# A change to a kernel

A Trainium2 kernel in raw Bass. Each change is traced through the code before it is run; then its result is given, and at the end why.

## The inputs

From the reference program:

~~~python
D_MODEL = 1024
BATCH = 1
SEQ = 1024
DEPTH = 1
DEC_BATCH = 8
DEC_SEQ = 16
PAST_LEN = 128
CHUNK = 64
N_META = 16
QBLOCK = 128
H_A = 4
DK_A = 32
DV_A = 64
GATE_RANK = 16
GATE_TAU = 16.0
H_B = 4
DH_B = 64
CONV_W = 4
H_C = 8
HKV_C = 2
DH_C = 64
H_IDX = 4
D_IDX = 32
TOPK_KEYS = 256
N_EXPERTS = 16
N_GROUPS = 4
TOPK_GROUPS = 1
TOP_K = 2
D_EXPERT = 256
W_A = H_A * DV_A
W_B = H_B * DH_B
W_C = H_C * DH_C
D_MIX = W_A + W_B + W_C
LN_EPS = 1e-5
ALPHA = (2 * DEPTH) ** 0.25
BETA = (8 * DEPTH) ** -0.25
_SPLITS = (
    ('a_q', H_A * DK_A), ('a_k', H_A * DK_A), ('a_v', W_A), ('a_g', GATE_RANK), ('a_r', W_A),
    ('b_qk', 2 * W_B), ('b_v', W_B), ('b_i', H_B), ('b_f', H_B), ('b_o', W_B),
    ('c_q', W_C), ('c_k', HKV_C * DH_C), ('c_v', HKV_C * DH_C),
    ('c_qi', H_IDX * D_IDX), ('c_w', H_IDX), ('c_ki', D_IDX),
)
D_IN = sum(n for _, n in _SPLITS)
kernel_name = 'hybrid_gla_mlstm_dsa_moe_stream_step'
~~~

The reference program's inputs, by name, type and shape:

~~~text
x_prompt: float32 [1, 1024, 1024]
x_sample: float32 [8, 16, 1024]
cache_k: float32 [1, 8, 128, 2, 64]
cache_v: float32 [1, 8, 128, 2, 64]
cache_kidx: float32 [1, 8, 128, 32]
state_gla: float32 [1, 8, 4, 32, 64]
state_mlstm_c: float32 [1, 8, 4, 64, 64]
state_mlstm_n: float32 [1, 8, 4, 64]
state_mlstm_m: float32 [1, 8, 4]
state_conv: float32 [1, 8, 3, 512]
meta_tokens: float32 [16, 1024]
ln_in_g: float32 [1024]
ln_in_b: float32 [1024]
w_in: float32 [1, 1024, 2748]
b_in: float32 [1, 2748]
w_gla_gate: float32 [1, 16, 128]
b_gla_gate: float32 [1, 128]
g_gla_norm: float32 [1, 256]
conv_w: float32 [1, 4, 512]
conv_b: float32 [1, 512]
b_forget: float32 [1, 4]
g_mlstm_norm: float32 [1, 256]
w_out: float32 [1, 1024, 1024]
ln1_g: float32 [1, 1024]
ln1_b: float32 [1, 1024]
w_router: float32 [1024, 16]
b_router: float32 [16]
w_gate: float32 [1, 16, 1024, 256]
w_up: float32 [1, 16, 1024, 256]
w_down: float32 [1, 16, 256, 1024]
ln2_g: float32 [1, 1024]
ln2_b: float32 [1, 1024]
~~~

## The kernel

This version passes the check below. Parts that the changes do not touch are left out, as marked.

~~~python
from contextlib import ExitStack
import concourse.bass as bass
import numpy as np
from concourse import mybir
F32 = mybir.dt.float32
I32 = mybir.dt.int32
U32 = mybir.dt.uint32
BF16 = mybir.dt.bfloat16
ALU = mybir.AluOpType
ACT = mybir.ActivationFunctionType
AX = mybir.AxisListType
ds = bass.ds
P = 128
D = 1024
KD = D // P
SEQ, NSEQ, SLEN, META = 1024, 8, 16, 16
NT = SEQ // P
SAMPLE = NT
MT = NT + 1
TOK = SEQ + NSEQ * SLEN
TT = TOK // P
ALL = TOK + META
PROMPT = META + SEQ
# ... lines 24 to 26 left out
HC, KVC, DHC = 8, 2, 64
HI, DI = 4, 32
# ... lines 29 to 35 left out
AV, AR, BV, BO, CV, CK, CI, CW = 0, 256, 512, 768, 1024, 1152, 1280, 1312
TM, TG = 1320, 440
F_QI, F_KI, F_AQ, F_AK, F_BQ, F_BK, F_CQ, F_CK, F_MISC = 0, 1, 2, 3, 4, 6, 8, 12, 13
FM = 14
# ... lines 40 to 49 left out
    def __init__(self, eng, sem, base=0):
        self.eng, self.sem, self.base, self.k = eng, sem, base, 0
    def link(self, ins):
        self.k += 1
        ins.then_inc(self.sem, 1)
        self.eng.wait_ge(self.sem, self.base + self.k)
# ... lines 56 to 69 left out
def cols(m, name):
    a, b = CONSTS[name]
    return m.const[:, a:b]
class Bump:
    def __init__(self, m, tag, start, end):
        self.m, self.tag, self.o, self.end = m, tag, start, end
    def __call__(self, name, shape, dtype=F32):
        n = int(np.prod(shape[1:])) * 4
        at = self.o
        self.o = at + (n + 31) // 32 * 32
        assert self.o <= self.end, (self.tag, name, self.o - self.end)
        return self.m.at(self.tag + name, shape, at, dtype)
def over(ap, shape):
    return ap.broadcast_to(shape)
def phase_norm_in(nc, m, d):
    with ExitStack() as ctx:
        sem = Semaphores(nc, "p1_")
        al = Bump(m, "p1_", m.FMO + F_AQ * ALL * 4, m.HTO)
        m.wtm, m.btm = al("wtm", [P, KD, TM]), al("btm", [P, TM])
        m.own_o = al.o
        al = Bump(m, "p1_", m.SCR, m.END)
        gb, x, h0 = al("gb", [P, 2, D]), al("x", [P, 3, D]), al("h0", [P, 3, D])
        stats, mv = al("stats", [P, 3, 2, 6]), al("mv", [P, 3, 4])
        pT = [ctx.enter_context(nc.psum_tensor(f"p1_T{i}", [P, 4, P], F32)) for i in range(4)]
        gb_in, consts_in, w_in = sem("gb_in"), sem("consts_in"), sem("w_in")
        x_in, h0_out = [sem(f"x_in{i}") for i in range(3)], [sem(f"h0_out{i}") for i in range(3)]
        dve_own, act_own, scaled = sem("dve_own"), sem("act_own"), sem("scaled")
        var_ready, rstd_ready, xn_ready, h0_ready = sem("var_ready"), sem("rstd_ready"), sem("xn_ready"), sem("h0_ready")
        turned, hT_copied = sem("turned"), sem("hT_copied")
        ctx.enter_context(sem)
        with nc.Block() as block:
# ... lines 101 to 173 left out
                def copy(r, u, rows=P):
                    t = 3 * r + u
                    dst = m.hT[:, :, ds(META + t * P, P)] if rows == P else m.hT[:, :, 0:META]
                    act.wait_ge(h0_ready, t + 1)
                    if rows == P:
                        act.dma_start(m.h0_dram[ds(t * P, P), :], h0[:, u, :]).then_inc(h0_out[u], 16)
                    for b in range(2):
                        act.wait_ge(turned, 2 * t + b + 1)
                        nc.scalar.copy(dst[:, 4 * b:4 * b + 4, :], pT[b][:, :, 0:rows]).then_inc(hT_copied, 1)
# ... lines 183 to 199 left out
            def _(pe):
                pe.wait_ge(consts_in, 16)
                def turn(r, u, rows=P):
                    t = 3 * r + u
                    pe.wait_ge(h0_ready, t + 1)
                    for b in range(2):
                        if not isinstance(r, int) or r or u:
                            pe.wait_ge(hT_copied, 2 * t - 1 + b)
                        for k in range(4):
                            mm = nc.tensor.transpose(pT[b][:, k, 0:rows], h0[0:rows, u, (4 * b + k) * P:(4 * b + k + 1) * P],
                                                     cols(m, "ident")[0:rows, 0:rows])
                        mm.then_inc(turned, 1)
# ... lines 212 to 217 left out
SK = 2 * P
NK = [META + P * (t + 1) for t in range(NT)] + [SK]
KEY_AT = [sum(NK[:t]) for t in range(TT + 1)]
LATE = (NT - 2, NT - 1)
EXTRA = 4
SCORE_AT = [sum(NK[s] for s in range(t) if (s in LATE) == (t in LATE)) for t in range(TT)] + [
    sum(NK[t] for t in range(TT) if t not in LATE) + EXTRA]
# ... lines 225 to 230 left out
def q_cols(t):
    return slice(META + P * t, META + P * t + P)
# ... lines 233 to 235 left out
def key_bias(nc, own, m, t, taken):
    N, at = NK[t], KEY_AT[t]
# ... lines 238 to 245 left out
def phase_project(nc, m, d):
    with ExitStack() as ctx:
        sem = Semaphores(nc, "p2_")
        m.bias = m.at("key_bias", [P, KEY_AT[TT]], m.END - TT * 1024 - BIAS_BYTES, BF16)
        al = Bump(m, "p2_", m.SCR, m.END - TT * 1024 - BIAS_BYTES)
        w, score = al("w", [P, 2, KD, P]), al("score", [P, SCORE_AT[TT]])
        hist, up, wc = al("hist", [P, 4, NSEQ, 3]), al("up", [P, NSEQ, SLEN + 3]), al("wc", [P, 4, 5])
        last_p, last_s = al("last_p", [P, 4, 3]), al("last_s", [P, 4, NSEQ, 3])
        both = Bump(m, "p2_", al.o, al.o + 8192)
        relu = al("relu", [P, 4, 512])
# ... lines 256 to 274 stand in the diff
            @block.sync
            def _(sp):
                for u in range(2):
                    sp.dma_start(w[:, u, :, :], d["w_fm"][u, :, :, :]).then_inc(w_in[u], 16)
                sp.dma_start(bfm[:, :], d["b_fm"]).then_inc(b_in, 16)
                sp.dma_start(kiC[:, :, :], d["kiT_cache"]).then_inc(kiC_in, 16)
                sp.dma_start(hist[:, :, :, :], d["conv_hist"]).then_inc(conv_in, 16)
                sp.dma_start(wc[:, :, :], d["conv_wb"]).then_inc(conv_in, 16)
                with sp.Fori(1, FM // 2) as r:
                    for u in range(2):
                        sp.wait_ge(fm_ready, 6 * r + (3 * u - 3))
# ... lines 286 to 290 left out
                sp.wait_ge(bias_added, len(groups))
                n = 0
                for name, c, width in (("k", CK, 128), ("v", CV, 128), ("kidx", CI, DI)):
                    out = d["p_" + name]
                    sp.dma_start(out[0:META, :], m.tm[0:META, MT, c:c + width]).then_inc(rows_out, 16)
                    sp.dma_start(out[META:PROMPT, :].rearrange("(j p) c -> p j c", p=P),
                                   m.tm[:, 0:NT, c:c + width]).then_inc(rows_out, 16)
                    sp.dma_start(d["s_" + name], m.tm[:, SAMPLE, c:c + width]).then_inc(rows_out, 16)
                    n += 3
                sp.wait_ge(rows_out, 16 * n)
            @block.gpsimd
            def _(pool):
# ... lines 303 to 315 left out
                for c in range(4):
# ... lines 317 to 331 left out
                    for j in range(1, 4):
# ... lines 333 to 336 left out
                        ins = g.tensor_tensor(accs, accs, parts, ALU.add)
                        if j < 3:
                            own.link(ins)
                    ins.then_inc(acc_ready, 1)
                for c in range(2):
                    pool.wait_ge(silu_ready, 3 + c)
# ... lines 343 to 353 stand in the diff
                        free(c)
                        for k in range(KD):
                            mm = nc.tensor.matmul(ps[3 * u + c][:, 0:b - a], w[:, u, k, :], m.hT[:, k, a:b],
# ... lines 357 to 365 stand in the diff
                        pe.wait_ge(qiz_ready, 1)
                    for a, b in key_spans(t):
# ... lines 368 to 374 stand in the diff
                                for i in range(NSEQ):
                                    nc.tensor.matmul(bank[:, 0:P], qiz[i_rows(h), i, :], kiC[i_rows(h), i, :],
                                                     start=i == 0, stop=i == NSEQ - 1)
                                mm = nc.tensor.matmul(bank[:, P:SK], m.fm[i_rows(h), F_QI, q_cols(t)],
# ... lines 379 to 395 stand in the diff
                    for u in range(2):
                        tile(r, u, lambda c: pe.wait_ge(fm_copied, 6 * r + (3 * u + c - 5)))
            @block.scalar
            def _(act):
                act.wait_ge(b_in, 16)
                def feature_tile(r, u):
                    for c, (a, b) in enumerate(spans):
                        act.wait_ge(fm_ready, 6 * r + (3 * u + c + 1))
                        nc.scalar.activation(m.fm[:, 2 * r + u, a:b], ps[3 * u + c][:, 0:b - a], ACT.Identity,
# ... lines 405 to 410 stand in the diff
                        for h in range(HI):
# ... lines 412 to 423 stand in the diff
                with act.Fori(1, F_BK // 2) as r:
                    for u in range(2):
# ... lines 426 to 430 left out
                    nc.scalar.activation(m.fm[:, F_BQ + c, :], acc[:, :], ACT.Silu).then_inc(silu_ready, 1)
# ... lines 432 to 441 stand in the diff
                        for h in range(HI):
                            n_raw += 1
# ... lines 444 to 452 stand in the diff
                    own.link(nc.vector.memset(score_of(m, score, t, NK[t] - 64, NK[t])[0:64], NEG))
                own.link(nc.vector.memset(score[:, SCORE_AT[NT] + SK:SCORE_AT[TT]], 3e38))
                new = score_of(m, score, NT, P, SK)
                own.link(nc.vector.tensor_tensor(new, new, cols(m, "otherseq"), ALU.add))
                for t in range(TT):
# ... lines 458 to 463 left out
                    src = score_of(m, score, t, 0, N if t < NT else N + EXTRA)
                    def a_round(k):
                        nc.vector.max(top[:, :], src).then_inc(round_own, 1)
                        dve.wait_ge(round_own, 2 * k + 1)
                        nc.vector.match_replace(src, top[:, :], src, TAKEN).then_inc(round_own, 1)
# ... lines 469 to 481 left out
    own.link(nc.scalar.activation(out, out, ACT.Exp, scale=-1.0))
    return nc.scalar.activation(out, out, ACT.Ln, bias=1.0)
def phase_gla(nc, m, d):
    with ExitStack() as ctx:
        sem = Semaphores(nc, "p4_")
        al = Bump(m, "p4_", m.HTO, m.CO)
# ... lines 488 to 491 left out
        al = Bump(m, "p4_", m.SCR, m.END - TT * 1024 - BIAS_BYTES)
# ... lines 493 to 495 left out
        kdT, S, upd = al("kdT", [P, 2, P]), al("S", [P, 256]), al("upd", [P, 256])
# ... lines 497 to 499 left out
        pA, pK, pO, pS = (ctx.enter_context(nc.psum_tensor("p4_" + n, [P, 512], F32)) for n in "AKOS")
        par_in, s0_in, out = sem("par_in"), sem("s0_in"), sem("out")
        z_ready, soft_ready, cum_ready, exps_ready = sem("z_ready"), sem("soft_ready"), sem("cum_ready"), sem("exps_ready")
        dve_own, act_own, pool_own = sem("dve_own"), sem("act_own"), sem("pool_own")
# ... lines 504 to 506 left out
        o_ready, o_copied, upd_ready, state_ready = sem("o_ready"), sem("o_copied"), sem("upd_ready"), sem("state_ready")
        zeroed, state_done, vz_ready, sample_upd = sem("zeroed"), sem("state_done"), sem("vz_ready"), sem("sample_upd")
# ... lines 509 to 614 left out
                def copies(t, u, rows=P):
                    act.wait_ge(kdT_ready, t + 1)
                    nc.scalar.copy(kdT[0:rows, u, :], pK[0:rows, 0:P]).then_inc(kdT_copied, 1)
# ... lines 618 to 640 left out
                    nc.tensor.transpose(pK[:, 0:P], kd[:, u, :], cols(m, "ident")).then_inc(kdT_ready, 1)
# ... lines 642 to 653 left out
                nc.tensor.transpose(pK[0:META, 0:P], kd[:, 0, 0:META], cols(m, "ident")).then_inc(kdT_ready, 1)
# ... lines 655 to 680 left out
def phase_mlstm(nc, m, d):
    with ExitStack() as ctx:
        sem = Semaphores(nc, "p5_")
        nlast, mlast = m.at("p5_nlast", [P, 2, NSEQ], m.HTO + 7 * ALL * 4 + 3264), m.at("p5_mlast", [P, NSEQ + 1], m.HTO + 7 * ALL * 4 + 3328)
        VE = DVA + 1
        al = Bump(m, "p5_", m.HTO, m.CO)
# ... lines 687 to 691 left out
        al = Bump(m, "p5_", m.SCR, m.END - TT * 1024 - BIAS_BYTES)
# ... lines 693 to 695 left out
        al = Bump(m, "p5_", m.FMO + F_AQ * ALL * 4, m.FMO + F_BQ * ALL * 4)
# ... lines 697 to 699 left out
        pA, pM, pK, pI, pN, pC, pX, pY = (ctx.enter_context(nc.psum_tensor("p5_" + n, [P, 512], F32)) for n in "AMKINCXY")
# ... lines 701 to 846 left out
                def output(t):
                    own.link(nc.vector.scalar_tensor_tensor(den[:, :], tot[:, :, DVA], -1.0, tot[:, :, DVA], ALU.mult, ALU.max))
                    own.link(nc.vector.tensor_tensor(den[:, :], den[:, :], gtm[:, t, 3, :], ALU.max))
                    own.link(nc.vector.reciprocal(den[:, :], den[:, :]))
                    own.link(nc.vector.tensor_tensor(heads4(m.tm[:, t, BV:BV + 256]), tot[:, :, 0:DVA], head(den[:, :]), ALU.mult))
# ... lines 852 to 904 left out
                        mm = nc.tensor.transpose(banks[g][0:META, P:2 * P], gates[:, 0:META], cols(m, "ident"))
# ... lines 906 to 914 left out
                        mm = nc.tensor.transpose(pK[0:rows, P * p:P * p + P], m.fm[:, F_BK + p, src], cols(m, "ident"))
# ... lines 916 to 970 left out
def phase_dsa(nc, m, d):
    with ExitStack() as ctx:
        sem = Semaphores(nc, "p6_")
        GQ = HC // KVC
        al = Bump(m, "p6_", m.HTO, m.CO)
# ... lines 976 to 997 stand in the diff
        n_logits = {(t, h): sum(1 for x in logits if x[:2] <= (t, h)) for t, h in heads}
        def blocks(t):
            return [(META + P * j, P) for j in range(t + 1)] + [(0, META)] if t < NT else [(0, P), (P, P)]
        groups = [(n, g) for n, (t, h) in enumerate(heads) for g in range(-(-len(blocks(t)) // 4))]
        ctx.enter_context(sem)
        with nc.Block() as block:
            @block.sync
            def _(sp):
                sp.dma_start(g[:, :, :], d["g_norms"].partition_broadcast(P)).then_inc(g_in, 16)
                sp.dma_start(kC[:, :, :], d["kT_cache"]).then_inc(caches_in, 16)
                sp.dma_start(vC[:, :, :], d["v_cache"]).then_inc(caches_in, 16)
                sp.wait_ge(caches_in, 32)
            @block.gpsimd
            def _(pool):
# ... lines 1012 to 1014 left out
                each = lambda ap: over(ap.unsqueeze(3), [P, 2, 4, 64])
                def head_sums(out, src):
                    n = 32
                    while n:
                        dst = tree[:, :, :, 0:n] if n > 1 else out.unsqueeze(3)
                        chain.link(nc.gpsimd.tensor_tensor(dst, src[:, :, :, 0:n], src[:, :, :, n:2 * n], ALU.add))
                        src, n = tree, n // 2
                for t in range(TT):
# ... lines 1023 to 1025 left out
                    nc.gpsimd.tensor_tensor(heads4(cen[:, t, :, :]), o, each(mean[:, t, :, :]), ALU.subtract).then_inc(centred, 1)
                    pool.wait_ge(centred, t + 1)
# ... lines 1028 to 1036 stand in the diff
                                          own(m.fm[:, F_CQ + c, :])).then_inc(qz_ready, 1)
                pool.wait_ge(g_in, 16)
                pool.wait_ge(rstd_ready, 1)
                for t in range(TT):
                    c4, gate = cen[:, t, :, :], halves(t)[:, :, 1, :]
# ... lines 1042 to 1060 stand in the diff
                rounds = per_tile * len(LATE)
                for t in range(TT):
                    for h in range(HC):
                        g = t * HC + h
                        while n_round < rounds and n_round * sum(weight) < rounds * sum(weight[:g + 1]):
                            late = LATE[n_round // per_tile]
                            src = score_of(m, None, late, 0, NK[late])
                            own.link(nc.vector.max(top[:, :], src))
                            own.link(nc.vector.match_replace(src, top[:, :], src, TAKEN))
                            n_round += 1
                            if n_round % per_tile == 0:
# ... lines 1072 to 1082 stand in the diff
                        dve.wait_ge(masked, n_log)
                        if len(ks) > 1:
                            own.link(nc.vector.tensor_reduce(pmax[:, g % 2, 3:4], pmax[:, g % 2, 0:len(ks)], AX.X, ALU.max))
                            top_col = 3
                        else:
# ... lines 1088 to 1145 stand in the diff
                def logit_products(g):
                    nonlocal n_log
                    t, h = heads[g]
                    if g == NT * HC:
                        pe.wait_ge(caches_in, 32)
                        pe.wait_ge(qz_ready, 4)
                    q = m.fm[kv_rows(h), F_CQ + h % GQ, q_cols(t)]
                    for a, b in key_spans(t):
                        if n_log >= 4:
                            pe.wait_ge(masked, n_log - 3)
                        bank = pL[n_log % 4]
                        if t < NT:
                            mm = nc.tensor.matmul(bank[:, 0:b - a], q, m.fm[kv_rows(h), F_CK, a:b])
                        else:
                            for i in range(NSEQ):
                                nc.tensor.matmul(bank[:, 0:P], qz[kv_rows(h), h % GQ, i, :], kC[kv_rows(h), i, :],
                                                 start=i == 0, stop=i == NSEQ - 1)
                            mm = nc.tensor.matmul(bank[:, P:SK], q, m.fm[kv_rows(h), F_CK, PROMPT:ALL])
                        mm.then_inc(logit_ready, 1)
                        n_log += 1
                n_turned = 0
                def turn(g):
# ... lines 1168 to 1209 stand in the diff
        al = Bump(m, "p7_", m.FMO, m.CO)
# ... lines 1211 to 1220 stand in the diff
            "w_in dve_own act_own pool_own y_turned yT_copied mixed pre_ready var_ready rstd_ready xn_ready "
            "h1_ready h1_turned h1T_copied routed r_copied").split())
        h0_in, h1_out = [sem(f"h0_in{u}") for u in range(3)], [sem(f"h1_out{u}") for u in range(3)]
        ctx.enter_context(sem)
        with nc.Block() as block:
# ... lines 1226 to 1278 left out
            def _(act):
                own = Chain(act, act_own)
                def y_copy(t):
# ... lines 1282 to 1289 stand in the diff
                        act.wait_ge(routed, t - 1)
                    for b in range(2):
                        nc.scalar.copy(hT[:, t % 2, 4 * b:4 * b + 4, :], pH[:, 4 * b:4 * b + 4, :]).then_inc(h1T_copied, 1)
                y_copy(0)
                for t in range(TT):
# ... lines 1295 to 1301 left out
                    nc.scalar.activation(mv[:, u, 3:4], mv[:, u, 3:4], ACT.Exp, scale=-0.5).then_inc(rstd_ready, 1)
                h_copy(TT - 1)
            @block.tensor
# ... lines 1305 to 1321 stand in the diff
                    pe.wait_ge(h1_ready, t + 1)
                    if t:
                        pe.wait_ge(h1T_copied, 2 * t)
                    for k in range(KD):
                        mm = nc.tensor.transpose(pH[:, k, :], h1[:, t % 3, k * P:(k + 1) * P], cols(m, "ident"))
# ... lines 1327 to 1335 left out
                pe.wait_ge(w_in, 16 * (KD + 2))
# ... lines 1337 to 1350 left out
def phase_route(nc, m, d):
    with ExitStack() as ctx:
        sem = Semaphores(nc, "p8_")
        al = Bump(m, "p8_", m.SCR, m.END - 1024)
        T16 = lambda n: al(n, [P, TT, NE])
        s, sb, e1, e2, both, tmp, pos = (T16(n) for n in ("s", "sb", "e1", "e2", "both", "tmp", "pos"))
# ... lines 1357 to 1361 left out
        before, count = al("before", [P, TT, NE]), al("count", [P, NE])
# ... lines 1363 to 1366 left out
        rows = al("rows", [P, 2, TT, 2], I32)
# ... lines 1368 to 1378 left out
        w_first, own_s, b_in, exp_in, exp_out, both_ready, ranked, table_ready, filled, scattered, table_in = (sem(n) for n in (
# ... lines 1380 to 1494 left out
        sem = Semaphores(nc, "p9_")
        al = Bump(m, "p9_", m.MOE_O, m.CO)
        wgu, wd = m.wgu, m.wd
        x, xT, ys = al("x", [P, 3, D]), al("xT", [P, 3, KD, P]), al("ys", [P, 3, D])
        al = Bump(m, "p9_", m.SCR, m.END)
        he, sg, heT = al("he", [P, 3, DE]), al("sg", [P, 3, DE]), al("heT", [P, 3, 2, P])
        entry, gate = al("entry", [P, 3, 2], I32), al("gate", [P, 3, 1], I32)
        pT = ctx.enter_context(nc.psum_tensor("p9_T", [P, KD, P], F32))
        pG = [ctx.enter_context(nc.psum_tensor(f"p9_G{i}", [P, 512], F32)) for i in range(3)]
        pH = ctx.enter_context(nc.psum_tensor("p9_H", [P, 2, P], F32))
        pY = ctx.enter_context(nc.psum_tensor("p9_Y", [P, 2, 512], F32))
        (w_in, gather_held, gate_ready, entry_ready, turned, xT_copied, gu_ready, silu_ready, he_ready, h_turned, heT_ready, y_ready, ys_ready, held) = (
            sem(n) for n in "w_in gather_held gate_ready entry_ready turned xT_copied gu_ready silu_ready he_ready h_turned heT_ready y_ready ys_ready held".split())
# ... lines 1508 to 1621 left out
                def turn(r, u, later):
                    t = 3 * r + u
                    pe.wait_ge(x_in[u], 16 * r + 16)
                    if later or u:
                        pe.wait_ge(xT_copied, 2 * t)
                    for k in range(KD):
                        mm = nc.tensor.transpose(pT[:, k, :], x[:, u, k * P:(k + 1) * P], cols(m, "ident"))
                    mm.then_inc(turned, 1)
# ... lines 1630 to 1648 left out
                        mm = nc.tensor.transpose(pH[:, k, :], he[:, u, k * P:(k + 1) * P], cols(m, "ident"))
# ... lines 1650 to 1691 left out
        sem = Semaphores(nc, "pa_")
        al = Bump(m, "pa_", m.TMO + 1024, m.CO)
# ... lines 1694 to 1698 left out
        (g_in, dve_own, act_own, sum_ready, var_ready, rstd_ready, scaled, y_ready) = (sem(n) for n in (
            "g_in dve_own act_own sum_ready var_ready rstd_ready scaled y_ready").split())
# ... lines 1701 to 1763 left out
    def at(name, shape, offset, dtype=F32):
        return nc.alloc_sbuf_tensor_at(name, shape, dtype, offset=base + offset)
    m.at = at
    m.TMO = 0
    m.FMO = m.TMO + (TT + 1) * TM * 4
# ... lines 1769 to 1772 left out
    m.tm = at("tm", [P, TT + 1, TM], m.TMO)
    m.fm = at("fm", [P, FM, ALL], m.FMO)
    m.hT = at("hT", [P, KD, ALL], m.HTO)
# ... lines 1776 to 1810 left out
    s, at = {}, 0
# ... lines 1812 to 1817 left out
    wt, bt = pick([s["a_v"], s["a_r"], s["b_v"], s["b_o"], s["c_v"], s["c_k"], s["c_ki"], s["c_w"], TM - CW - 4])
# ... lines 1819 to 1841 left out
    rows = lambda n, *s: g[n].reshape(*s)
# ... lines 1843 to 1852 left out
    P, NSEQ = 128, 8
# ... lines 1854 to 1881 left out
~~~

## The check

Each version is built for the chip and then run in the instruction-level simulator with its race detector on. The run must end, and the outputs must be finite and agree with the reference within bounds. A version can fail by a data race, a semaphore race, a deadlock, NaN or inf, wrong values, a read of memory that it has not written, or a refusal by the build. The simulator fills memory that was never written with NaN and refuses most reads of bytes that still belong to an earlier tile.

## Change 1, to the kernel above

~~~diff
--- before.py
+++ after.py
@@ -256,19 +256,20 @@
         acc, part = both("acc", [P, ALL]), both("part", [P, PROMPT // 2 + P])
         al = Bump(m, "p2_", m.END - TT * 1024, m.END)
         m.late_score = al("late_score", [P, sum(NK[t] for t in LATE)])
-        bfm, top, wt = al("bfm", [P, FM]), al("top", [P, 8]), al("wt", [P, TT, HI])
+        bfm, top = al("bfm", [P, FM]), al("top", [P, 8])
         al = Bump(m, "p2_", m.own_o, m.HTO)
         qiz, kiC = al("qiz", [P, NSEQ, P]), al("kiC", [P, NSEQ, P])
         ps = [ctx.enter_context(nc.psum_tensor(f"p2_{i}", [P, 512], F32)) for i in range(6)]
         w_in = [sem("w_in0"), sem("w_in1")]
-        (b_in, rows_out, kiC_in, wt_ready, wt_copied, fm_ready, fm_copied, tm_ready, tm_copied, bias_added, zeroed, qiz_ready,
+        (b_in, rows_out, kiC_in, fm_ready, fm_copied, tm_ready, tm_copied, bias_added, zeroed, qiz_ready,
          raw_ready, relu_ready, relu_used, dve_own, round_own, conv_in, pool_own, acc_ready, silu_ready, keys_scaled, conv_out) = (sem(n) for n in (
-            "b_in rows_out kiC_in wt_ready wt_copied fm_ready fm_copied tm_ready tm_copied bias_added zeroed qiz_ready "
+            "b_in rows_out kiC_in fm_ready fm_copied tm_ready tm_copied bias_added zeroed qiz_ready "
             "raw_ready relu_ready relu_used dve_own round_own conv_in pool_own acc_ready silu_ready keys_scaled conv_out").split())
         spans = [(0, 512), (512, 1024), (1024, ALL)]
         i_rows = lambda h: slice(DI * h, DI * h + DI)
         n_relu = HI * sum(len(key_spans(t)) for t in range(TT))
-        groups = [(t, g) for t in range(TT + 1) for g in range(3)]
+        groups = [(t, 2) for t in range(TT + 1)] + [(t, g) for t in range(TT + 1) for g in range(2)]
+        EARLY_TM = TT + 1
         rows_of = lambda t: META if t == MT else P
         ctx.enter_context(sem)
         with nc.Block() as block:
@@ -343,11 +344,6 @@
                     g.tensor_scalar(m.fm[:, F_BK + c, :], m.fm[:, F_BK + c, :], DHB ** -0.5, None, ALU.mult).then_inc(keys_scaled, 1)
             @block.tensor
             def _(pe):
-                for t in range(TT):
-                    for k in range(KD):
-                        mm = nc.tensor.matmul(ps[5][:, HI * t:HI * t + HI], m.hT[:, k, q_cols(t)], m.wtm[:, k, CW:CW + HI],
-                                              start=k == 0, stop=k == KD - 1)
-                mm.then_inc(wt_ready, 1)
                 def tile(r, u, free):
                     pe.wait_ge(w_in[u], 16 * r + 16)
                     for c, (a, b) in enumerate(spans):
@@ -357,9 +353,22 @@
                                                   start=k == 0, stop=k == KD - 1)
                         mm.then_inc(fm_ready, 1)
                 tile(0, 0, lambda c: None)
-                tile(0, 1, lambda c: pe.wait_ge(wt_copied, 1) if c == 2 else None)
+                tile(0, 1, lambda c: None)
+                def token_tile(n):
+                    t, g = groups[n]
+                    rows = rows_of(t)
+                    for k in range(KD):
+                        stream = m.hT[:, k, q_cols(t)] if rows == P else m.hT[:, k, 0:META]
+                        mm = nc.tensor.matmul(ps[n % 6][0:rows, 0:TG], stream, m.wtm[:, k, g * TG:(g + 1) * TG],
+                                              start=k == 0, stop=k == KD - 1)
+                    mm.then_inc(tm_ready, 1)
+                for n in range(EARLY_TM):
+                    if n < 6:
+                        pe.wait_ge(fm_copied, n + 1)
+                    else:
+                        pe.wait_ge(tm_copied, n - 5)
+                    token_tile(n)
                 n_raw = 0
-                pe.wait_ge(fm_copied, 6)
                 for t in range(TT):
                     if t == NT:
                         pe.wait_ge(kiC_in, 16)
@@ -368,7 +377,9 @@
                         for h in range(HI):
                             if n_raw >= 6:
                                 pe.wait_ge(relu_ready, n_raw - 5)
-                            bank = ps[n_raw % 6]
+                            else:
+                                pe.wait_ge(tm_copied, EARLY_TM - 5 + n_raw)
+                            bank = ps[(EARLY_TM + n_raw) % 6]
                             if t < NT:
                                 mm = nc.tensor.matmul(bank[:, 0:b - a], m.fm[i_rows(h), F_QI, q_cols(t)], m.fm[i_rows(h), F_KI, a:b])
                             else:
@@ -379,17 +390,11 @@
                                                       m.fm[i_rows(h), F_KI, PROMPT:ALL])
                             mm.then_inc(raw_ready, 1)
                             n_raw += 1
-                for n, (t, g) in enumerate(groups):
-                    if n >= 6:
+                pe.wait_ge(relu_ready, n_raw)
+                for n in range(EARLY_TM, len(groups)):
+                    if n >= EARLY_TM + 6:
                         pe.wait_ge(tm_copied, n - 5)
-                    elif n == 0:
-                        pe.wait_ge(relu_ready, n_raw)
-                    rows = rows_of(t)
-                    for k in range(KD):
-                        stream = m.hT[:, k, q_cols(t)] if rows == P else m.hT[:, k, 0:META]
-                        mm = nc.tensor.matmul(ps[n % 6][0:rows, 0:TG], stream, m.wtm[:, k, g * TG:(g + 1) * TG],
-                                              start=k == 0, stop=k == KD - 1)
-                    mm.then_inc(tm_ready, 1)
+                    token_tile(n)
                 for u in range(2):
                     tile(1, u, lambda c: pe.wait_ge(tm_copied, len(groups) - 5 + 3 * u + c))
                 with pe.Fori(2, FM // 2) as r:
@@ -405,6 +410,12 @@
                                              bias=bfm[:, ds(2 * r + u, 1)]).then_inc(fm_copied, 1)
                 for u in range(2):
                     feature_tile(0, u)
+                def token_copy(n):
+                    t, g = groups[n]
+                    act.wait_ge(tm_ready, n + 1)
+                    nc.scalar.copy(m.tm[0:rows_of(t), t, g * TG:(g + 1) * TG], ps[n % 6][0:rows_of(t), 0:TG]).then_inc(tm_copied, 1)
+                for n in range(EARLY_TM):
+                    token_copy(n)
                 n_raw = 0
                 for t in range(TT):
                     for a, b in key_spans(t):
@@ -412,12 +423,11 @@
                             act.wait_ge(raw_ready, n_raw + 1)
                             if n_raw >= 4:
                                 act.wait_ge(relu_used, n_raw - 3)
-                            nc.scalar.activation(relu[:, n_raw % 4, 0:b - a], ps[n_raw % 6][:, 0:b - a], ACT.Relu,
+                            nc.scalar.activation(relu[:, n_raw % 4, 0:b - a], ps[(EARLY_TM + n_raw) % 6][:, 0:b - a], ACT.Relu,
                                                  scale=DI ** -0.5 * HI ** -0.5).then_inc(relu_ready, 1)
                             n_raw += 1
-                for n, (t, g) in enumerate(groups):
-                    act.wait_ge(tm_ready, n + 1)
-                    nc.scalar.copy(m.tm[0:rows_of(t), t, g * TG:(g + 1) * TG], ps[n % 6][0:rows_of(t), 0:TG]).then_inc(tm_copied, 1)
+                for n in range(EARLY_TM, len(groups)):
+                    token_copy(n)
                 act.wait_ge(bias_added, len(groups))
                 nc.scalar.activation(m.tm[:, 0:TT, AR:AR + 256], m.tm[:, 0:TT, AR:AR + 256], ACT.Silu)
                 nc.scalar.activation(m.tm[:, 0:TT, BO:BO + 256], m.tm[:, 0:TT, BO:BO + 256], ACT.Sigmoid)
@@ -432,10 +442,7 @@
             @block.vector
             def _(dve):
                 own = Chain(dve, dve_own)
-                dve.wait_ge(wt_ready, 1)
-                nc.vector.tensor_tensor(wt[:, :, :], ps[5][:, 0:TT * HI].rearrange("p (t h) -> p t h", h=HI),
-                                        over(m.btm[:, CW:CW + HI].unsqueeze(1), [P, TT, HI]), ALU.add).then_inc(wt_copied, 1)
-                dve.wait_ge(wt_copied, 1)
+                dve.wait_ge(bias_added, EARLY_TM)
                 n_raw = 0
                 for t in range(TT):
                     for a, b in key_spans(t):
@@ -444,9 +451,9 @@
                             dve.wait_ge(relu_ready, n_raw)
                             r, out = relu[:, (n_raw - 1) % 4, 0:b - a], score_of(m, score, t, a, b)
                             if h == 0:
-                                ins = nc.vector.tensor_scalar(out, r, wt[:, t, h:h + 1], None, ALU.mult)
+                                ins = nc.vector.tensor_scalar(out, r, m.tm[:, t, CW + h:CW + h + 1], None, ALU.mult)
                             else:
-                                ins = nc.vector.scalar_tensor_tensor(out, r, wt[:, t, h:h + 1], out, ALU.mult, ALU.add)
+                                ins = nc.vector.scalar_tensor_tensor(out, r, m.tm[:, t, CW + h:CW + h + 1], out, ALU.mult, ALU.add)
                             ins.then_inc(relu_used, 1)
                             dve.wait_ge(relu_used, n_raw)
                 for t in range(NT):
@@ -976,22 +983,21 @@
         qz = al("qz", [P, 4, NSEQ, P])
         kC, vC = al("kC", [P, NSEQ, P]), al("vC", [P, NSEQ, P])
         al = Bump(m, "p6_", m.SCR, m.END - TT * 1024 - BIAS_BYTES)
-        logit = al("logit", [P, 2, PROMPT])
-        pT = al("pT", [P, 2, NT + 1, P])
+        logit = al("logit", [P, 3, PROMPT])
+        pT = [al("pT0", [P, NT + 1, 2, P]), Bump(m, "p6_", m.FMO, m.FMO + F_AQ * ALL * 4)("pT1", [P, NT + 1, 2, P])]
         pmax, nmax, total, rden = (al(n, s) for n, s in (("pmax", [P, 2, 4]), ("nmax", [P, 2]),
-                                                               ("total", [P, 2, HC]), ("rden", [P, HC])))
+                                                               ("total", [P, 3]), ("rden", [P, 3])))
         top, sq, g = al("top", [P, 8]), al("sq", [P, 2, 256]), al("g", [P, 2, 256])
         tree = al("tree", [P, 2, 4, 32])
         mean, var = al("mean", [P, TT, 2, 4]), al("var", [P, TT, 2, 4])
         cen = m.at("p6_cen", [P, TT, 2, 256], m.FMO + F_BQ * ALL * 4)
-        pTz = m.at("p6_pTz", [P, NSEQ, P], m.FMO + F_AQ * ALL * 4)
         pL = [ctx.enter_context(nc.psum_tensor(f"p6_L{i}", [P, 512], F32)) for i in range(4)]
         pP = [ctx.enter_context(nc.psum_tensor(f"p6_P{i}", [P, 4, P], F32)) for i in range(2)]
         pO = [ctx.enter_context(nc.psum_tensor(f"p6_O{i}", [P, 512], F32)) for i in range(2)]
         (g_in, norm_own, pool_own, centred, var_ready, rstd_ready, caches_in, zeroed, qz_ready, dve_own, logit_ready,
-         masked, nmax_ready, exp_ready, turned, pT_copied, o_ready, o_used, act_own) = (sem(n) for n in (
+         masked, nmax_ready, exp_ready, turned, pT_copied, o_ready, o_used, rden_ready, normal_ready, full_copied) = (sem(n) for n in (
             "g_in norm_own pool_own centred var_ready rstd_ready caches_in zeroed qz_ready dve_own logit_ready "
-            "masked nmax_ready exp_ready turned pT_copied o_ready o_used act_own").split())
+            "masked nmax_ready exp_ready turned pT_copied o_ready o_used rden_ready normal_ready full_copied").split())
         kv_rows = lambda h: slice(64 * (h // GQ), 64 * (h // GQ) + 64)
         heads = [(t, h) for t in range(TT) for h in range(HC)]
         logits = [(t, h, s) for t, h in heads for s in range(len(key_spans(t)))]
@@ -1028,9 +1034,8 @@
                     chain.link(nc.gpsimd.tensor_tensor(sq[:, :, :], cen[:, t, :, :], cen[:, t, :, :], ALU.mult))
                     head_sums(var[:, t, :, :], heads4(sq[:, :, :]))
                 nc.gpsimd.tensor_scalar(var[:, :, :, :], var[:, :, :, :], 1.0 / 64, EPS, ALU.mult, ALU.add).then_inc(var_ready, 1)
-                nc.gpsimd.memset(pTz[:, :, :], 0.0).then_inc(zeroed, 1)
                 nc.gpsimd.memset(qz[:, :, :, :], 0.0).then_inc(zeroed, 1)
-                pool.wait_ge(zeroed, 2)
+                pool.wait_ge(zeroed, 1)
                 own = lambda ap: ap[:, PROMPT:ALL].rearrange("p (i t) -> p i t", t=SLEN)
                 for c in range(4):
                     nc.gpsimd.tensor_copy(bass.AP(qz, c * NSEQ * P, [[4 * NSEQ * P, P], [P + SLEN, NSEQ], [1, SLEN]]),
@@ -1042,19 +1047,19 @@
                     chain.link(nc.gpsimd.tensor_tensor(heads4(c4), heads4(c4), each(var[:, t, :, :]), ALU.mult))
                     chain.link(nc.gpsimd.tensor_tensor(c4, c4, g[:, :, :], ALU.mult))
                     nc.gpsimd.tensor_tensor(gate, gate, c4, ALU.mult)
-            def finish(dve, own, t):
-                dve.wait_ge(o_ready, (t + 1) * HC)
-                dve.wait_ge(centred, t + 1)
-                own.link(nc.vector.reciprocal(rden[:, :], total[:, t % 2, :]))
-                for c, first in ((AV, 0), (BV, GQ)):
-                    ins = nc.vector.tensor_tensor(m.tm[:, t, c:c + 256].rearrange("p (h v) -> p h v", v=64),
-                                                  pO[t % 2][:, 64 * first:64 * first + 256].rearrange("p (h v) -> p h v", v=64),
-                                                  over(rden[:, first:first + GQ].unsqueeze(2), [P, GQ, 64]), ALU.mult)
-                    ins.then_inc(o_used, 1)
-                dve.wait_ge(o_used, 2 * t + 2)
             @block.vector
             def _(dve):
                 own = Chain(dve, dve_own)
+                def reciprocal(g):
+                    dve.wait_ge(exp_ready, g + 1)
+                    nc.vector.reciprocal(rden[:, g % 3:g % 3 + 1], total[:, g % 3:g % 3 + 1]).then_inc(rden_ready, 1)
+                def output(q):
+                    t, j = q // 4, q % 4
+                    dve.wait_ge(o_ready, q + 1)
+                    dve.wait_ge(centred, t + 1)
+                    c = (AV, BV)[j // 2] + P * (j % 2)
+                    for i in range(2):
+                        nc.vector.tensor_copy(m.tm[64 * i:64 * i + 64, t, c:c + P], pO[q % 2][0:64, P * i:P * i + P]).then_inc(o_used, 1)
                 n_log = n_round = 0
                 weight = [NK[t] for t in range(LATE[1]) for h in range(HC)]
                 per_tile = TOPK_P // 8
@@ -1072,11 +1077,12 @@
                                 key_bias(nc, own, m, late, src)
                         if g >= 2:
                             dve.wait_ge(exp_ready, g - 1)
-                            dve.wait_ge(turned, sum(1 for x in groups if x[0] <= g - 2))
+                        if g >= 3:
+                            dve.wait_ge(turned, sum(1 for x in groups if x[0] <= g - 3))
                         ks = key_spans(t)
                         for s, (a, b) in enumerate(ks):
                             dve.wait_ge(logit_ready, n_log + 1)
-                            nc.vector.tensor_tensor_reduce(logit[:, g % 2, a:b], pL[n_log % 4][:, 0:b - a],
+                            nc.vector.tensor_tensor_reduce(logit[:, g % 3, a:b], pL[n_log % 4][:, 0:b - a],
                                                            m.bias[:, KEY_AT[t] + a:KEY_AT[t] + b], 1.0,
                                                            -3e38, ALU.add, ALU.max, pmax[:, g % 2, s:s + 1]).then_inc(masked, 1)
                             n_log += 1
@@ -1088,58 +1094,62 @@
                             top_col = 0
                         nc.vector.tensor_scalar(nmax[:, g % 2:g % 2 + 1], pmax[:, g % 2, top_col:top_col + 1], -DHC ** -0.5, None,
                                                 ALU.mult).then_inc(nmax_ready, 1)
-                        if h == 1 and t > 0:
-                            finish(dve, own, t - 1)
-                finish(dve, own, TT - 1)
+                        if g:
+                            reciprocal(g - 1)
+                        if g >= 5 and g % 2:
+                            output((g - 5) // 2)
+                reciprocal(len(heads) - 1)
+                output(len(heads) // 2 - 2)
+                output(len(heads) // 2 - 1)
             @block.scalar
             def _(act):
                 own = Chain(act, norm_own)
                 def exponent(g):
                     t, h = heads[g]
                     act.wait_ge(nmax_ready, g + 1)
-                    if t >= 2 and h == 0:
-                        act.wait_ge(o_used, 2 * (t - 2) + 2)
-                    nc.scalar.activation(logit[:, g % 2, 0:NK[t]], logit[:, g % 2, 0:NK[t]], ACT.Exp, scale=DHC ** -0.5,
-                                         bias=nmax[:, g % 2:g % 2 + 1], accum_out=total[:, t % 2, h:h + 1]).then_inc(exp_ready, 1)
+                    if g >= 3:
+                        act.wait_ge(rden_ready, g - 2)
+                    nc.scalar.activation(logit[:, g % 3, 0:NK[t]], logit[:, g % 3, 0:NK[t]], ACT.Exp, scale=DHC ** -0.5,
+                                         bias=nmax[:, g % 2:g % 2 + 1], accum_out=total[:, g % 3:g % 3 + 1]).then_inc(exp_ready, 1)
+                def normalise(g):
+                    t, h = heads[g]
+                    act.wait_ge(rden_ready, g + 1)
+                    act.wait_ge(exp_ready, g + 1)
+                    nc.scalar.activation(logit[:, g % 3, 0:NK[t]], logit[:, g % 3, 0:NK[t]], ACT.Copy,
+                                         scale=rden[:, g % 3:g % 3 + 1]).then_inc(normal_ready, 1)
                 n_turned = 0
                 def copies(g):
                     nonlocal n_turned
                     t, h = heads[g]
                     bl = blocks(t)
+                    q = g // 2
+                    if q >= 2:
+                        act.wait_ge(o_ready, q - 1)
                     for k in range(-(-len(bl) // 4)):
                         act.wait_ge(turned, n_turned + 1)
-                        if g >= 2:
-                            act.wait_ge(o_ready, g - 1)
                         part = bl[4 * k:4 * k + 4]
                         bank = pP[n_turned % 2]
                         full = [x for x in part if x[1] == P]
-                        if t == NT:
-                            act.wait_ge(zeroed, 2)
-                            if g > NT * HC:
-                                act.wait_ge(o_ready, g)
-                            nc.scalar.copy(bass.AP(pTz, 0, [[NSEQ * P, P], [P + SLEN, NSEQ], [1, SLEN]]),
-                                           bank[:, 0, :].rearrange("p (i t) -> p i t", t=SLEN)).then_inc(act_own, 1)
-                            nc.scalar.copy(pT[:, g % 2, 0, :], bank[:, 1, :]).then_inc(pT_copied, 1)
-                        else:
+                        if full:
+                            ins = nc.scalar.copy(pT[q % 2][:, 4 * k:4 * k + len(full), g % 2, :], bank[:, 0:len(full), :])
+                        if len(full) < len(part):
                             if full:
-                                ins = nc.scalar.copy(pT[:, g % 2, 4 * k:4 * k + len(full), :], bank[:, 0:len(full), :])
-                            if len(full) < len(part):
-                                if full:
-                                    ins.then_inc(act_own, 1)
-                                ins = nc.scalar.copy(pT[0:META, g % 2, 4 * k + len(full), :], bank[0:META, len(full), :])
-                            ins.then_inc(pT_copied, 1)
+                                ins.then_inc(full_copied, 1)
+                            ins = nc.scalar.copy(pT[q % 2][0:META, 4 * k + len(full), g % 2, :], bank[0:META, len(full), :])
+                        ins.then_inc(pT_copied, 1)
                         n_turned += 1
-                for g in range(len(heads)):
-                    t, h = heads[g]
+                for g in range(len(heads) + 2):
                     if g == 3 * HC:
                         act.wait_ge(var_ready, 1)
                         flat = var[:, :, :, :].rearrange("p t g h -> p (t g h)")
                         own.link(nc.scalar.activation(flat, flat, ACT.Ln))
                         nc.scalar.activation(flat, flat, ACT.Exp, scale=-0.5).then_inc(rstd_ready, 1)
-                    exponent(g)
-                    if g:
-                        copies(g - 1)
-                copies(len(heads) - 1)
+                    if g < len(heads):
+                        exponent(g)
+                    if 1 <= g <= len(heads):
+                        normalise(g - 1)
+                    if g >= 2:
+                        copies(g - 2)
             @block.tensor
             def _(pe):
                 n_log = 0
@@ -1168,42 +1178,46 @@
                     nonlocal n_turned
                     t, h = heads[g]
                     bl = blocks(t)
-                    pe.wait_ge(exp_ready, g + 1)
+                    pe.wait_ge(normal_ready, g + 1)
                     for k in range(-(-len(bl) // 4)):
                         if n_turned >= 2:
                             pe.wait_ge(pT_copied, n_turned - 1)
                         for j, (a, n) in enumerate(bl[4 * k:4 * k + 4]):
-                            mm = nc.tensor.transpose(pP[n_turned % 2][0:n, j, :], logit[:, g % 2, a:a + n], cols(m, "ident"))
+                            mm = nc.tensor.transpose(pP[n_turned % 2][0:n, j, :], logit[:, g % 3, a:a + n], cols(m, "ident"))
                         mm.then_inc(turned, 1)
                         n_turned += 1
-                def values(g):
+                def values(q):
+                    g = 2 * q
                     t, h = heads[g]
                     bl = blocks(t)
-                    pe.wait_ge(pT_copied, sum(1 for x in groups if x[0] <= g))
-                    if h == 0 and t >= 2:
-                        pe.wait_ge(o_used, 2 * t - 2)
-                    out = pO[t % 2][:, 64 * h:64 * h + 64]
+                    pe.wait_ge(pT_copied, sum(1 for x in groups if x[0] <= g + 1))
+                    if q >= 2:
+                        pe.wait_ge(o_used, 2 * (q - 2) + 2)
+                    out = pO[q % 2][0:64, 0:2 * P]
+                    turned_p = pT[q % 2]
                     c = CV + 64 * (h // GQ)
                     if t == NT:
-                        pe.wait_ge(act_own, sum(1 for tt, hh in heads[:NT * HC] if len(blocks(tt)) % 4 != 1) + h + 1)
+                        nc.tensor.matmul(out, m.tm[:, SAMPLE, c:c + 64], turned_p[:, 1, :, :].rearrange("p h t -> p (h t)"),
+                                         start=True, stop=False, skip_group_check=True)
+                        each = out.rearrange("p (h t) -> p h t", h=2)
                         for i in range(NSEQ):
-                            nc.tensor.matmul(out, pTz[:, i, :], vC[:, i, c - CV:c - CV + 64], start=i == 0, stop=False)
-                        mm = nc.tensor.matmul(out, pT[:, g % 2, 0, :], m.tm[:, SAMPLE, c:c + 64], start=False, stop=True)
+                            own = slice(SLEN * i, SLEN * i + SLEN)
+                            mm = nc.tensor.matmul(each[:, :, own], vC[:, i, c - CV:c - CV + 64], turned_p[:, 0, :, own],
+                                                  start=False, stop=i == NSEQ - 1, skip_group_check=True)
                     else:
                         for j, (a, n) in enumerate(bl):
                             src = m.tm[0:n, j if n == P else MT, c:c + 64]
-                            mm = nc.tensor.matmul(out, pT[0:n, g % 2, j, :], src, start=j == 0, stop=j == len(bl) - 1)
+                            mm = nc.tensor.matmul(out, src, turned_p[0:n, j, :, :].rearrange("p h t -> p (h t)"),
+                                                  start=j == 0, stop=j == len(bl) - 1)
                     mm.then_inc(o_ready, 1)
-                for g in range(len(heads)):
-                    t, h = heads[g]
-                    logit_products(g)
-                    if g:
-                        turn(g - 1)
-                    if g > 1:
-                        values(g - 2)
-                turn(len(heads) - 1)
-                values(len(heads) - 2)
-                values(len(heads) - 1)
+                for g in range(len(heads) + 3):
+                    if g < len(heads):
+                        logit_products(g)
+                    if 2 <= g < len(heads) + 2:
+                        turn(g - 2)
+                    if g >= 4 and g % 2 == 0:
+                        values(g // 2 - 2)
+                values(len(heads) // 2 - 1)
 def phase_out(nc, m, d):
     with ExitStack() as ctx:
         sem = Semaphores(nc, "p7_")
@@ -1211,10 +1225,11 @@
         w, wr, gb = al("w_out", [P, KD, D]), al("w_router", [P, KD, NE]), al("gb", [P, 2, D])
         h0, pre, h1 = (al(n, [P, 3, D]) for n in ("h0", "pre", "h1"))
         al = Bump(m, "p7_", m.SCR, m.END)
-        yT, hT = al("yT", [P, 2, KD, P]), al("h1T", [P, 2, KD, P])
+        MAJOR = (2, 3, 6, 7)
+        yT, hT = al("yT", [P, 2, 4, P]), al("h1T", [P, 2, KD, P])
         stats, mv = al("stats", [P, 3, 2, 6]), al("mv", [P, 3, 4])
         m.rl = m.at("router_logits", [P, TT, NE], m.END - 1024)
-        pT, pH = ctx.enter_context(nc.psum_tensor("p7_T", [P, KD, P], F32)), ctx.enter_context(nc.psum_tensor("p7_H", [P, KD, P], F32))
+        pT, pH = ctx.enter_context(nc.psum_tensor("p7_T", [P, 4, P], F32)), ctx.enter_context(nc.psum_tensor("p7_H", [P, KD, P], F32))
         pY, pR = ctx.enter_context(nc.psum_tensor("p7_Y", [P, 2, 512], F32)), ctx.enter_context(nc.psum_tensor("p7_R", [P, 512], F32))
         (w_in, dve_own, act_own, pool_own, y_turned, yT_copied, mixed, pre_ready, var_ready, rstd_ready, xn_ready,
          h1_ready, h1_turned, h1T_copied, routed, r_copied) = (sem(n) for n in (
@@ -1282,8 +1297,7 @@
                     act.wait_ge(y_turned, t + 1)
                     if t >= 2:
                         act.wait_ge(mixed, t - 1)
-                    for b in range(2):
-                        nc.scalar.copy(yT[:, t % 2, 4 * b:4 * b + 4, :], pT[:, 4 * b:4 * b + 4, :]).then_inc(yT_copied, 1)
+                    nc.scalar.copy(yT[:, t % 2, :, :], pT[:, :, :]).then_inc(yT_copied, 1)
                 def h_copy(t):
                     act.wait_ge(h1_turned, t + 1)
                     if t >= 2:
@@ -1305,17 +1319,18 @@
             def _(pe):
                 def turn(t):
                     if t:
-                        pe.wait_ge(yT_copied, 2 * t)
-                    for k in range(KD):
-                        mm = nc.tensor.transpose(pT[:, k, :], m.tm[:, t, k * P:(k + 1) * P], cols(m, "ident"))
+                        pe.wait_ge(yT_copied, t)
+                    for i, k in enumerate(MAJOR):
+                        mm = nc.tensor.transpose(pT[:, i, :], m.tm[:, t, k * P:(k + 1) * P], cols(m, "ident"))
                     mm.then_inc(y_turned, 1)
                 def mix(t):
-                    pe.wait_ge(yT_copied, 2 * t + 2)
+                    pe.wait_ge(yT_copied, t + 1)
                     if t:
                         pe.wait_ge(pre_ready, t)
                     for b in range(2):
                         for k in range(KD):
-                            mm = nc.tensor.matmul(pY[:, b, :], yT[:, t % 2, k, :], w[:, k, 512 * b:512 * b + 512],
+                            y = yT[:, t % 2, MAJOR.index(k), :] if k in MAJOR else m.tm[:, t, k * P:(k + 1) * P]
+                            mm = nc.tensor.matmul(pY[:, b, :], y, w[:, k, 512 * b:512 * b + 512],
                                                   start=k == 0, stop=k == KD - 1)
                     mm.then_inc(mixed, 1)
                 def turn_h1(t):
~~~

### Trace

**1. The hunks.**
- Project, allocation: `wt`, `wt_ready`, `wt_copied` go; `groups` becomes ten `(t, 2)` then twenty `(t, g<2)`; `EARLY_TM` = 10.
- Project, PE: `wt` matmuls go; `token_tile(0..9)` precede the raw scores; raw bank becomes `ps[(10+n_raw)%6]`.
- Project, ACT: `token_copy(0..9)` early; relu follows the new bank.
- Project, DVE: waits `bias_added >= 10`, reads `m.tm[:, t, CW+h]`.
- DSA, allocation: `logit` 3 slots; `pT` two tensors, `pT1` at `m.FMO`; `total`, `rden` [P,3]; `pTz` goes; three new semaphores.
- DSA, Pool: `pTz` memset goes; `zeroed >= 1`.
- DSA, DVE: `finish` replaced by `reciprocal`, `output`.
- DSA, ACT: `normalise` added; `copies` per head pair, lag 2.
- DSA, PE: `values(q)` makes a transposed output `pO[q%2][0:64, 0:256]`.
- Out: only chunks 2, 3, 6, 7 are transposed; `yT_copied` counts one per tile.

**2. Early token tiles.** Tile n uses `ps[n%6]`. For n<6 `fm_copied >= n+1` frees the bank that feature copy n+1 read. For n=6..9, `tm_copied >= 1..4` frees banks 0..3. Group 2 covers columns 880..1319, holding CW=1312..1315, so the weights exist after ten groups.

**3. Raw banks.** n_raw=0 takes bank 4, last used by tile 4, wait `tm_copied >= 5`. n_raw=2 takes bank 0, tile 6, wait 7. n_raw=5 takes bank 3, tile 9, wait 10. Later trips wait `relu_ready >= n_raw-5`. The dropped `fm_copied >= 6` is issued by tile 5. Tiles 10..15 follow `relu_ready >= n_raw`, after ACT's early copies; tile 16 (bank 4, last tile 10) waits 11. `tile(1,0)`, c=0 waits 25, the copy of tile 24 in bank 0. All banks close.

**4. `bias_added`.** Its incrementing lines are left out (Pool's lines 303 to 315 are unprinted). The printed DVE lines do not increment it before the wait, and the printed code shows no cycle: ACT's ten copies depend only on PE.

**5. DSA space.** `logit` grows 1040×4 = 4160 B. `pT0` is 9×2×128×4 = 9216 B, as before. `pT1` needs 9216 B of 2×1168×4 = 9344 B. It overlays F_QI and F_KI, whose printed readers are all in the project phase; ACT writes it in `copies` before `values` reads it. SCR and END are left out, so no total forms.

**6. Liveness.** PE trip g: logits(g), turn(g-2), values(g/2-2). ACT trip g: exponent(g), normalise(g-1), copies(g-2). DVE trip g: reduce, nmax, reciprocal(g-1), output((g-5)/2).
- normalise(g-1) needs `rden_ready >= g`, given in DVE trip g, which needs exponent(g-1).
- DVE trip g needs turn(g-3), PE trip g-1.
- values(0), PE trip 4, needs copies(1), ACT trip 3, needing turn(1), PE trip 3.
- output(0), DVE trip 5, needs that values(0).
- values(2), PE trip 8, needs `o_used >= 2` from trip 5.
- copies(4), ACT trip 6, needs `o_ready >= 1`.
- Tail: 72 heads; the loop ends at 74 with values(35−0=37−2=35). The trailing `values(len(heads)//2 - 1)` is also values(35).

**7. Is pair 35 computed twice?** `range(len(heads) + 3)` runs g=0..74. g=72 gives values(34), g=74 gives values(35). The line after the loop issues values(35) again. Its waits, `pT_copied >=` all groups and `o_used >= 2*33+2 = 68`, are already met. It writes `pO[1][0:64, 0:256]` once more, beginning with `start=True`.

The first values(35) raises `o_ready` to 36. DVE's `output(35)` waits `o_ready >= 36` and reads `pO[1][0:64, 0:128]` and `[128:256]`. The repeat raises it to 37, which nobody awaits. The repeat does not wait for `o_used >= 72`, and DVE does not wait for 37. PE's write and DVE's read of the same bytes are unordered on every schedule. The Trainium skill, PSUM — Partial Sum Buffer, states that two engines in one bank and quadrant at once collide, with wrong data. The wait for 36 can only be crossed by the first increment, matmuls completing in program order, so the defect is in the data access.

**8. Earlier slots.** `logit` slot g%3: DVE's write waits `turned` through head g-3, which follows normalise(g-3). `total` slot: exponent(g) waits `rden_ready >= g-2`, reciprocal(g-3). `rden` slot: reciprocal(g) overwrites what normalise(g-3) read; DVE trip g+1 has waited turn(g-2), behind `normal_ready`. `nmax`: `exp_ready >= g-1`. `pT[q%2]`: `o_ready >= q-1` covers values(q-2). `pO[q%2]`: `o_used >= 2(q-2)+2`. `pP` reuse waits `pT_copied` on the group's last copy; where `full_copied` marks an earlier copy, that shape existed with `act_own`, whose wait served only the removed `pTz` read; the Trainium skill, PSUM — Partial Sum Buffer, gives the ScalarE queue as strict FIFO, and both copies only read the bank.

**9. `output` operands.** It reads PSUM partitions 0..63 and writes SBUF 0..63 or 64..127, fp32, one PSUM input. Whether a shift of 64 partitions is accepted the Trainium skill does not say directly. The overwrite of AV/BV waits `centred >= t+1`. Pool's later gate writes sit in `halves(t)[:, :, 1, :]`, whose definition is left out.

**10. Sample values.** The first matmul, start=True, writes all 256 columns of quadrants 0..1 and sets their bits. The eight following ones address [2,16] strided columns and add. Contraction is over 128 cache keys, rhs `turned_p[:, 0, :, own]`, written by the copy of two full blocks. Prompt tiles read `[0:16]` of the meta block, as written. Arithmetic holds, given `vC` laid out keys by partition as the old rhs use implies.

**11. Out phase.** Pair q lands at chunk 0, 1, 4, 5 (AV, AV+128, BV, BV+128) as features by tokens, head 2j on rows 0..63, which is the lhsT layout `mix` reads directly. `turn(t)` waits `yT_copied >= t`, `mix(t)` waits t+1, one increment per tile. Feature order equals the old layout.

**12. Forecast.** Steps 2, 3, 6, 8, 10 and 11 close. The build risks (step 5's unformed total, step 9's partition shift) and the unseen `bias_added` producer are possible only. The repeated values(35) is certain: an unordered PE write against DVE's read of `pO[1]`. The race detector should report a data race at the end of the DSA phase.

Verdict before the run: it fails with a data race (chance of passing: 6 in 100).

### Result

The version failed with a data race.

~~~text
PsumBankConflict: PSUM bank conflict (core 0): DVE READ(p6_O1) and the earlier PE WRITE(p6_O1) both use PSUM bank 7, partitions 0-31, and nothing orders them: the earlier instruction is PE instruction #1796 and engine DVE is only synchronized with PE instructions through #1787.
Prior Instruction I-7119 :  PE Matmult out=[dt.float32@p6_O1_set+112:[[512, 64], [128, 2], [1, 16]]] in=[dt.float32@p6_pT1_3672_set+112:[[2304, 128], [128, 2], [1, 16]], dt.float32@p6_vC_3669_set+960:[[1024, 128], [1, 64]]] start_tensor_calc=False stop_tensor_calc=True tile_size=(128, 64) tile_position=(0, 0)  update:S[p6_o_ready]++1
Current Instruction I-5172 : DVE TensorCopy wait:S[p6_centred]>=9 out=[dt.float32@tm_49_set+11200:[[13200, 64], [1, 128]]] in=[dt.float32@p6_O1_set:[[512, 64], [1, 128]]]  update:S[p6_o_used]++1
~~~

## Trying a fix

Step 7 found it: `range(len(heads) + 3)` already issues `values(35)`, and the trailing call repeats it. PE #1796 is the repeat's ninth matmul; DVE is synchronized only through #1787, nine earlier, when `output(35)` reads `p6_O1`. The second issue has to go.

~~~diff
--- before.py
+++ after.py
@@ -1218,5 +1218,4 @@
                     if g >= 4 and g % 2 == 0:
                         values(g // 2 - 2)
-                values(len(heads) // 2 - 1)
 def phase_out(nc, m, d):
     with ExitStack() as ctx:
~~~

The loop still issues each of the 36 pairs once, `values(35)` at g=74, so `o_ready` ends at 36, the count `output(35)` awaits. `values(35)` needs `o_used >= 68`, which `output(33)` gives in DVE trip 71, so no wait starves. No space or slot changes. What remains is a fault hidden behind the stop: the chunk order in phase_out, or numerical agreement. By the code both hold, so passing is likely. Chance of passing: 88 in 100.

The patched version passed the check.

The run confirms that the second issue of pair 35 was the fault and that no other stopped the check; the patched version was not run on a chip. Deleting the trailing call cures the fault: it adds no wait and gives up no overlap and no part of the change, since the loop keeps its three extra trips. The printed code shows no other place with this slip. No hunk was tested alone.

## Why change 1 failed

The deciding rule is that a wait for a count orders the reader after the writes that it counts and after none issued later; a later write to the same bytes must itself be ordered after the read. Before the change, the loop issued `values(g - 2)` through head 69 and the two calls after it issued heads 70 and 71, so each head was written once and DVE's last wait on `o_ready` covered the final write.

A chip could be harmed too (not run): where the two accesses overlap in time, the collision rule cited in step 7 applies. By the code, DVE could also read a partial sum after the restart.

The trace in hindsight. Step 7 decided it, and it holds. Step 6 holds one oddly written expression, "35−0=37−2=35"; the arithmetic is 74//2 − 2 = 35, which step 7 used. Steps 4, 5 and 9 rested on left-out lines (the `bias_added` producer, SCR and END, `halves`), and step 10 on an inferred `vC` layout. The patched version keeps all of these and the 64-partition shift in `output`, so they build, run to the end and match the reference in the simulator. What a chip does with the shifted copy is not run.

To carry over. When a software-pipelined loop gets a longer range or a new lag, evaluate each stage's index on the last trip and compare it with the calls after the loop. A repeated final matmul group rewrites a PSUM bank after the increment that its reader awaits.
